# A change to a kernel

A Trainium2 kernel in Tile. Each change is traced through the code before it is run; then its result is given, and at the end why.

## The inputs

From the reference program:

~~~python
D_MODEL = 2048
BATCH = 1
SEQ = 256
DEPTH = 1
N_META = 16
BLOCK_Q = 128
D_MIX = D_MODEL
D_ATTN = D_MIX // 2
D_CONV = D_MIX - D_ATTN
ATTN_HEAD_DIM = 128
N_ATTN_HEADS = D_ATTN // ATTN_HEAD_DIM
CONV_GROUP_DIM = 128
N_CONV_GROUPS = D_CONV // CONV_GROUP_DIM
GROUP_DIM = 128
N_GROUPS = D_MIX // GROUP_DIM
CONV_WIDTH = 3
D_FF = -(-8 * D_MODEL // (3 * 256)) * 256
D_IN = 3 * D_ATTN + 3 * D_CONV + N_ATTN_HEADS
EPS = 1e-6
NEG = -1e30
GRID_W = 64
CTX_LEN = 256
MLA_HEADS = 8
MLA_NOPE = 128
MLA_ROPE = 64
MLA_V = 128
MLA_Q_RANK = 512
MLA_KV_RANK = 512
MLA_SCALE = (MLA_NOPE + MLA_ROPE) ** -0.5
ROPE_BASE = 10000.0
NA_HEADS = 4
NA_HEAD_DIM = 128
NA_KH = 8
NA_KW = 16
NA_SCALE = NA_HEAD_DIM ** -0.5
FN_GROUPS = 4
FN_CH = 128
MLA_WIDTH = MLA_HEADS * MLA_V
NA_WIDTH = NA_HEADS * NA_HEAD_DIM
FN_WIDTH = FN_GROUPS * FN_CH
MIX_WIDTH = MLA_WIDTH + NA_WIDTH + FN_WIDTH
IN_SPLITS = (MLA_Q_RANK, MLA_KV_RANK, MLA_ROPE, NA_WIDTH, NA_WIDTH, NA_WIDTH, FN_WIDTH)
def setup_inputs(seed=0):
    out = dict(first_inputs(seed))
    for name, value in second_inputs(seed + 1).items():
        if name != "x":
            out[name + "_2"] = value
    return out
def setup_inputs(seed=0):
    import zlib
    import numpy as np
    out = dict(_drawn_inputs(seed))
    spreads = {}
    factors = {'out_gain': 3.505,
     'norm_ffn': 4.808,
     'final_norm': 2.731,
     'g_attn_2': 8.0,
     'g_ffn_2': 4.315,
     'g_q_2': 8.0,
     'g_kv_2': 8.0,
     'na_rpb_2': 8.0,
     'conv_b_2': 4.97,
     'g_final_2': 2.781}
    for name, (base, spread) in spreads.items():
        noise = np.random.default_rng([zlib.crc32(name.encode()), seed]).standard_normal(out[name].shape)
        drawn = base * np.exp(spread * noise) if base else spread * noise
        out[name] = __import__('jax').numpy.asarray(drawn.astype(out[name].dtype))
    for name, factor in factors.items():
        out[name] = (out[name] * factor).astype(out[name].dtype)
    return out
~~~

## The kernel

This version passes the check below. Parts that the changes do not touch are left out, as marked.

~~~python
from contextlib import ExitStack
import numpy as np
import concourse.bacc as bacc
import concourse.bass as bass
import concourse.tile as tile
from concourse import mybir
from concourse.bass_utils import run_bass_kernel_spmd
F32 = mybir.dt.float32
F32R = mybir.dt.float32r
AF = mybir.ActivationFunctionType
ALU = mybir.AluOpType
AX = mybir.AxisListType
P = 128
D = 2048
KT = 16
S = 256
NM = 16
TX = S + NM
# ... lines 19 to 21 left out
NAS = 128 ** -0.5
MLAS = 192 ** -0.5
THIRDS = [(0, 16), (16, 30), (30, 44)]
LN_EXP = "natural_log_exp_and_others"
# ... lines 26 to 32 stand in the diff
def _cols():
    o = 0
    for name, n in (
        ("norm_mix", 16), ("out_gain", 16), ("norm_ffn", 16), ("final_norm", 16), ("g_attn", 16),
        ("g_ffn", 16), ("g_final", 16), ("g_q", 4), ("g_kv", 4), ("conv_w", 24), ("conv_w_2", 264),
        ("conv_b_2", 88), ("b_mod", 96), ("b_f", 1),
    ):
        COLS[name] = o
# ... lines 41 to 52 stand in the diff
        self.w_pool = ctx.enter_context(tc.tile_pool(name="wsplit", bufs=self.BUFS))
        self.hook = hook
        self.order = {n: [] for n in PHASES}
        self.pos = 0
        self.loaded = 0
        self.prepped = 0
        self.raw = {}
        self.units = {}
    def load(self, n):
        while self.loaded < min(n, len(self.drams)):
            name, c = self.drams[self.loaded]
            t = self.raw_pool.tile([P, U, P], F32, tag="raw", name="raw")
            self.nc.sync.dma_start(out=t, in_=self.dr[name][c])
            self.raw[self.loaded] = t
            self.loaded += 1
    def prep(self, u):
        while self.prepped <= min(u, len(self.drams) - 1):
            v = self.prepped
            self.load(v + 1)
            src = self.raw.pop(v)
# ... lines 73 to 79 stand in the diff
            self.prepped += 1
            self.hook()
    def take(self, key, look=None):
# ... lines 83 to 86 left out
        wh, wl = self.units[u]
        return wh, wl, i
    def pad(self):
        while self.pos % U:
            self.order[self.drams[self.pos // U][0]].append(None)
# ... lines 92 to 98 stand in the diff
    pp = ctx.enter_context(tc.tile_pool(name="pp", bufs=3, space=bass.MemoryType.PSUM))
    ps2 = ctx.enter_context(tc.tile_pool(name="ps2", bufs=2, space=bass.MemoryType.PSUM))
    ps1 = ctx.enter_context(tc.tile_pool(name="ps1", bufs=1, space=bass.MemoryType.PSUM))
    tasks = []
    def tick():
        for g in list(tasks):
            try:
# ... lines 106 to 111 stand in the diff
    def pj():
        return pp.tile([P, 512], F32, tag="pj", name="pj")
# ... lines 114 to 186 stand in the diff
        o = COLS[name] + i
        return cols[:, o:o + n]
# ... lines 189 to 194 stand in the diff
            tl, i = self.t[k]
            return tl[:, i, 0, a:b]
        def l(self, k, a=None, b=None):
            tl, i = self.t[k]
            return tl[:, i, 1, a:b]
    def slots_a(n):
        return Act([
            (big.tile([P, 8, 2, n], F32R, tag="A1", name="A1"), 8),
            (big.tile([P, 4, 2, n], F32R, tag="A2a", name="A2a"), 4),
            (big.tile([P, 4, 2, n], F32R, tag="A2b", name="A2b"), 4),
        ])
    def slots_b(n):
        return Act([
            (big.tile([P, 8, 2, n], F32R, tag="B1", name="B1"), 8),
            (big.tile([P, 8, 2, n], F32R, tag="B2", name="B2"), 8),
        ])
    def split_from(act, k, src):
# ... lines 212 to 219 stand in the diff
    def proj(keys, act, ks, a, b, mid=None):
        pss = [pj() for _ in keys]
# ... lines 222 to 229 stand in the diff
        for k in range(nk):
            if taken is None:
                tk = [ws.take((w, k, c0 + c)) for c in range(4)]
            else:
                tk = taken[k]
            wh, wl, i = tk[0]
            assert i % 4 == 0
            for t, ps in zip(toks, pss):
                xh, xl = act.h(k, P * t, P * t + P), act.l(k, P * t, P * t + P)
# ... lines 239 to 242 left out
    def po(shape=(P, 512)):
        return ps1.tile(list(shape), F32, tag="po", name="po")
    def rsqrt(v, out):
        t = st([P, v.shape[-1]], "gt")
        A.activation(out, v, AF.Ln)
        A.activation(out, out, AF.Exp, scale=-0.5)
        A.activation(t, out, AF.Square)
        V.scalar_tensor_tensor(out=t, in0=t, scalar=-0.5, in1=v, op0=ALU.mult, op1=ALU.mult)
        V.scalar_tensor_tensor(out=out, in0=t, scalar=1.5, in1=out, op0=ALU.add, op1=ALU.mult)
    def rstd_of(ps, n, out):
        v = st([P, out.shape[-1]], "gv")
        V.tensor_scalar(v, ps, 1.0 / n, EPS, op0=ALU.mult, op1=ALU.add)
# ... lines 255 to 260 stand in the diff
        A.activation(h, resid[:, k, :], AF.Copy, scale=g)
# ... lines 262 to 299 stand in the diff
        z, t, s = (ft[:, i, :] for i in range(3))
# ... lines 301 to 309 stand in the diff
        V.tensor_tensor(s, s, t, op=ALU.mult)
        V.tensor_tensor(w, s, s, op=ALU.mult)
# ... lines 312 to 317 stand in the diff
            out=csum[0][:, 256:], in0=q, scalar=-2.0, in1=z, op0=ALU.mult, op1=ALU.add
        )
        step, cur = 1, 0
        while step < TX:
            a, b = csum[cur], csum[1 - cur]
# ... lines 323 to 338 stand in the diff
            ps = ps2.tile([P, 512], F32, tag="S", name="S")
            T.matmul(ps[:, :n], lhsT=q[:, P * i:P * i + P], rhs=k[:, :n], start=True, stop=False)
            T.matmul(ps[:, :n], lhsT=sel[:, P * h:P * h + P], rhs=cs[:, 256:256 + n], start=False, stop=True)
            sc.append(ps)
# ... lines 343 to 347 left out
        prob = []
        nm = st([P, 2], "nm")
# ... lines 350 to 358 left out
        for i, n in ((0, 144), (1, TX)):
            A.activation(
                prob[i], prob[i], AF.Exp, bias=nm[:, i:i + 1], scale=-1.0, accum_out=l[:, i:i + 1]
            )
        V.reciprocal(l, l)
# ... lines 364 to 369 stand in the diff
        T.transpose(t0[:, 128:256], prob[1][:, 16:144], ident)
        T.transpose(t0[:, 256:384], prob[1][:, 144:272], ident)
        T.transpose(t1[0:16, 0:128], prob[0][:, 0:16], ident)
        T.transpose(t1[0:16, 128:256], prob[1][:, 0:16], ident)
# ... lines 374 to 378 left out
        ps = po()
# ... lines 380 to 383 left out
        sq = st([P, S], "s1c")
# ... lines 385 to 389 left out
        V.scalar_tensor_tensor(out=q, in0=ps[:, :S], scalar=NAS, in1=rstd[:, NM:], op0=ALU.mult, op1=ALU.mult)
# ... lines 391 to 395 left out
    def first_group():
        pss = [pj() for _ in range(3)]
        keys = [("w_in_f", 0), ("w_in", 0), ("w_in", 8)]
        rng = [(0, TX), (NM, TX), (0, TX)]
# ... lines 400 to 504 stand in the diff
                V.tensor_tensor(acc2, acc2, sq, op=ALU.add)
    ctx_state = {}
    def mod_finish_a():
        for t, n in ((modx, 96), (modc, 32)):
# ... lines 509 to 514 left out
    def mod_finish_b():
        V.tensor_tensor(modx[:, 0, 32:96], modx[:, 0, 32:96], modx[:, 1, 32:96], op=ALU.add)
        V.tensor_tensor(modx[:, 0, 32:96], modx[:, 0, 32:96], col("b_mod", 32, 64), op=ALU.add)
        V.scalar_tensor_tensor(
# ... lines 519 to 535 stand in the diff
        for g in range(4):
            t = st([P, 4, S], "n4") if g else ca
            G.dma_start(out=t, in_=d["ctxT"][:, 4 * g:4 * g + 4, :])
            A.activation(t, t, AF.Square)
# ... lines 540 to 545 left out
        ps = po()
        T.matmul(ps[:, :S], lhsT=ones, rhs=ca[:, 0, :], start=True, stop=True)
        rc = st([P, S], "gr")
        rstd_of(ps[:, :S], D, rc)
        yield
        ch = slots_b(S)
        ctx_state["h"] = ch
# ... lines 553 to 595 stand in the diff
        r2 = st([P, S], "gr")
# ... lines 597 to 602 stand in the diff
        rstd_of(t, D, r2)
        yield
        for g in range(4):
            for i in range(4):
                k = 4 * g + i
                V.scalar_tensor_tensor(
# ... lines 609 to 615 stand in the diff
    kr = st([P, 512], "kr")
    ckvc = st([P, 4, S], "m4")
    def kn(h):
# ... lines 619 to 621 left out
    ch = ctx_state["h"]
    dftl = st([P, 2, 2, S], "ca")
    G.dma_start(out=dftl, in_=d["dftl"])
    cb = st([P, 4, S], "cb")
    rope, wfn = cb[:, 0:2, :], cb[:, 2:4, :].rearrange("p a (b c) -> p (a b) c", c=P)
    G.dma_start(out=rope, in_=d["rope"])
    G.dma_start(out=wfn, in_=d["w_fnet"])
    cc = st([P, 3 * P], "cc")
    perm, dftc = cc[:, 0:P], cc[:, P:]
# ... lines 631 to 669 stand in the diff
    def y2_split(tl, i, src):
        h = tl[:, i, 0, :]
        A.copy(h, src)
        V.tensor_tensor(tl[:, i, 1, :], src, h.bitcast(F32), op=ALU.subtract)
    def softmax_tail(prob, l):
# ... lines 675 to 681 stand in the diff
            for t in range(2):
                for qi in range(2):
                    kt = 2 * half + t
                    T.transpose(
                        tp[:, 256 * t + P * qi:256 * t + P * qi + P], prob[qi][:, P * kt:P * kt + P], ident
                    )
            pt = st([P, 512], "s2b")
            if half == 0:
                A.copy(pt, tp)
# ... lines 691 to 697 stand in the diff
                ps[:, :S], lhsT=vsl(kt), rhs=pts[kt // 2][:, 256 * (kt % 2):256 * (kt % 2) + 256],
                start=kt == 0, stop=kt == 3,
            )
        y2_split(tl, i, ps[:, :S])
# ... lines 702 to 707 stand in the diff
        prob = []
        for qi in range(2):
            ps = ps2.tile([P, 512], F32, tag="S", name="S")
            T.matmul(ps, lhsT=qn[:, h, P * qi:P * qi + P], rhs=kn(h), start=True, stop=True)
            p = pr[:, qi, :]
            V.tensor_tensor_reduce(p, ps, p, -1.0, -NEG * 10, ALU.add, ALU.min, nm[:, qi:qi + 1])
            A.activation(p, p, AF.Exp, bias=nm[:, qi:qi + 1], scale=-1.0, accum_out=l[:, qi:qi + 1])
# ... lines 715 to 730 stand in the diff
                T.matmul(
                    ps[:, :S], lhsT=xc[:, t, cs_, :], rhs=dftl[:, t, cs_, :], start=n == 0, stop=n == 3
# ... lines 733 to 741 stand in the diff
        for g in gens:
            yield from g
            yield
    for c in range(4):
        ps = proj([("qn", c)], xh, ALLK, 0, S)[0]
        A.activation(qn[:, c, :], ps[:, :S], AF.Copy, scale=NAS)
    for c in range(4):
        ps = proj([("kn", c)], xh, ALLK, 0, S)[0]
# ... lines 750 to 778 stand in the diff
        t = st([P, S], "s1c")
# ... lines 780 to 791 stand in the diff
        if g == 0:
            t0 = big.tile([P, 4, 512], F32, tag="A2b", name="vm0")
            vm[g] = [t0[:, t, :] for t in range(4)]
        else:
            t2 = [st([P, 2, 512], "m%d" % i) for i in (2, 3)]
            vm[g] = [t2[t // 2][:, t % 2, :] for t in range(4)]
        for pair in range(2):
            pss = proj_nat("uv", ckvn, 4, (2 * pair, 2 * pair + 1), 4 * g, taken=tk)
            for i, ps in enumerate(pss):
                if i == 0:
# ... lines 802 to 809 stand in the diff
        mx = st([P, 2], "mx")
        nm = st([P, 2], "nm")
        l = st([P, 2], "ll")
        prob = []
        for qi in range(2):
            ps = ps2.tile([P, 512], F32, tag="S", name="S")
            T.matmul(ps, lhsT=q[:, P * qi:P * qi + P], rhs=k, start=True, stop=False)
            T.matmul(ps, lhsT=qr[e:e + 64, P * qi:P * qi + P], rhs=kr[e:e + 64, :], start=False, stop=True)
            V.tensor_reduce(mx[:, qi:qi + 1], ps, axis=AX.X, op=ALU.max)
            V.tensor_scalar(nm[:, qi:qi + 1], mx[:, qi:qi + 1], -MLAS, None, op0=ALU.mult)
            p = pr[:, qi, :]
            A.activation(p, ps, AF.Exp, bias=nm[:, qi:qi + 1], scale=MLAS, accum_out=l[:, qi:qi + 1])
            prob.append(p)
# ... lines 823 to 875 stand in the diff
        w = [col("conv_w_2", 88 * j + c) for j in range(3)]
        A.activation(y, ps[:, :S], AF.Identity, scale=w[1], bias=col("conv_b_2", c))
        V.scalar_tensor_tensor(
            out=y[:, 1:], in0=ps[:, 0:S - 1], scalar=w[0], in1=y[:, 1:], op0=ALU.mult, op1=ALU.add
# ... lines 880 to 884 left out
    first = True
    for ti, (f0, f1) in enumerate(THIRDS):
# ... lines 887 to 889 left out
        while i < len(lst):
            n = 3 if first else 1
            first = False
            keys = [("w_up2", c) for c in lst[i:i + n]]
            pss = proj(keys, hf2, ALLK, 0, S)
# ... lines 895 to 903 left out
        last = ti == 2
        for j in range(KT):
# ... lines 906 to 908 left out
            V.scalar_tensor_tensor(
                out=xr[:, j, :], in0=ps[:, :S], scalar=modx[:, 0, 80 + j:81 + j], in1=xr[:, j, :],
                op0=ALU.mult, op1=ALU.add,
            )
# ... lines 913 to 919 stand in the diff
    T.matmul(ps[:, :S], lhsT=ones, rhs=acc[:, :S], start=True, stop=True)
    r = st([P, S], "gr")
    rstd_of(ps[:, :S], D, r)
# ... lines 923 to 946 left out
def _constants():
# ... lines 948 to 954 left out
    sel = np.zeros((8, 8, P), np.float32)
    for h in range(8):
        sel[h, h] = -1.0
# ... lines 958 to 981 left out
def _na_bias(rpb):
# ... lines 983 to 987 left out
    rc = np.where(inside, w[None, :] - w[:, None] + 15, 0)
# ... lines 989 to 996 left out
):
# ... lines 998 to 1000 left out
    cols = np.zeros((P, NCOLS), np.float32)
# ... lines 1002 to 1015 left out
    for nm, a in (("c_bc", c_2), ("cc_bc", c_ctx_2)):
# ... lines 1017 to 1046 left out
~~~

## The check

Each version is built for the chip and then run in the instruction-level simulator with its race detector on. The run must end, and the outputs must be finite and agree with the reference within bounds. A version can fail by a data race, a semaphore race, a deadlock, NaN or inf, wrong values, a read of memory that it has not written, or a refusal by the build. The simulator fills memory that was never written with NaN and refuses most reads of bytes that still belong to an earlier tile. Tile gives a tile its slot at its first write; tiles of one tag take their slots in the order in which the code first writes them, while other ready work may be reordered; a deadlock over slots is found when the kernel is built.

## Change 1, to the kernel above

~~~diff
--- before.py
+++ after.py
@@ -26,7 +26,7 @@
 U = 8
 BUFS = {
     "m0": 1, "m1": 1, "m2": 1, "m3": 1, "m4": 1, "m5": 1, "n4": 3, "s2a": 2, "s2b": 2, "s1a": 2, "s1b": 2,
-    "s1c": 2, "gr": 2, "gv": 1, "gt": 1, "kr": 1, "nm": 2, "ll": 2, "mx": 2, "ca": 1, "cb": 1, "cc": 1,
+    "s1c": 3, "gr": 2, "gv": 1, "gt": 1, "kr": 1, "nm": 2, "ll": 2, "mx": 2, "ca": 1, "cb": 1, "cc": 1,
 }
 PHASES = {"w1": 130, "w2": 264, "w3": 122, "w4": 264}
 COLS = {}
@@ -41,12 +41,40 @@
         o += n
     return o
 NCOLS = _cols()
+class Meter:
+    def __init__(self, engine, cost):
+        self.engine, self.cost, self.t = engine, cost, 0.0
+    def __getattr__(self, name):
+        f = getattr(self.engine, name)
+        def call(*args, **kw):
+            self.t += self.cost(name, args, kw)
+            return f(*args, **kw)
+        return call
+def _free(ap):
+    n = 1
+    for x in ap.shape[1:]:
+        n *= x
+    return n
+def _dve_cost(name, args, kw):
+    out = args[0] if args else kw["out"]
+    if name == "memset":
+        return 0.0
+    n = _free(args[1]) if name == "tensor_reduce" else _free(out)
+    return 65 + n / (1.92 if name == "tensor_scalar" else 0.96)
+def _pe_cost(name, args, kw):
+    rhs = kw.get("rhs", args[1] if len(args) > 1 else None)
+    n = _free(rhs)
+    if name == "transpose":
+        return 110.0
+    if rhs.dtype == F32R:
+        return 213.0 if n < 256 else 2 + n / 2.4
+    return 8 + 4 * n / 2.4
 class Stream:
     RAW = 4
     BUFS = 4
     LOOK = 3
-    def __init__(self, nc, ctx, tc, drams, hook):
-        self.nc = nc
+    def __init__(self, nc, vector, ctx, tc, drams, hook):
+        self.nc, self.vector = nc, vector
         self.drams = [(n, c) for n, cnt in PHASES.items() for c in range(cnt)]
         self.dr = drams
         self.raw_pool = ctx.enter_context(tc.tile_pool(name="wraw", bufs=self.RAW))
@@ -73,7 +101,7 @@
             wh = self.w_pool.tile([P, U, P], F32R, tag="wh", name="wh")
             wl = self.w_pool.tile([P, U, P], F32R, tag="wl", name="wl")
             self.nc.scalar.copy(wh, src)
-            self.nc.vector.tensor_tensor(wl, src, wh.bitcast(F32), op=ALU.subtract)
+            self.vector.tensor_tensor(wl, src, wh.bitcast(F32), op=ALU.subtract)
             self.units[v] = (wh, wl)
             self.units.pop(v - self.BUFS, None)
             self.load(v + 1 + self.RAW)
@@ -92,7 +120,7 @@
             self.pos += 1
 def body(tc, d, ctx):
     nc = tc.nc
-    V, A, T, G = nc.vector, nc.scalar, nc.tensor, nc.gpsimd
+    V, A, T, G = Meter(nc.vector, _dve_cost), nc.scalar, Meter(nc.tensor, _pe_cost), nc.gpsimd
     const = ctx.enter_context(tc.tile_pool(name="const", bufs=1))
     big = ctx.enter_context(tc.tile_pool(name="big", bufs=1))
     scr = ctx.enter_context(tc.tile_pool(name="scr", bufs=1))
@@ -106,6 +134,12 @@
                 next(g)
             except StopIteration:
                 tasks.remove(g)
+    def go(g):
+        if next(g, tasks) is not tasks:
+            tasks.append(g)
+    def drain_until(act, k):
+        while k not in act.done:
+            tick()
     def drain():
         while tasks:
             tick()
@@ -114,73 +148,80 @@
     def st(shape, tag, dt=F32):
         return scr.tile(shape, dt, tag=tag, name=tag, bufs=BUFS[tag])
     MODW = 1024
-    mod = {"credit": 0.0, "rate": 0.0, "i": 0, "ld": 0}
+    mod = {"i": 0, "ld": 0, "on": False, "ln": True}
     mod_list = [("A", kh, ct) for kh in range(2) for ct in range(32)]
     mod_list += [("B", kh, ct) for kh in range(2) for ct in range(32, 96)]
     mod_raw = {}
     mod_bc = {}
     modx = const.tile([P, 2, 96], F32, name="modx")
     modc = const.tile([P, 2, 32], F32, name="modc")
-    def mod_load():
-        while mod["ld"] < min(mod["i"] + 3, len(mod_list)):
-            _, kh, ct = mod_list[mod["ld"]]
-            t = st([P, MODW], "m%d" % (mod["ld"] % 3))
-            G.dma_start(out=t, in_=d["w_mod"][kh, ct])
-            mod_raw[mod["ld"]] = t
-            mod["ld"] += 1
-    def mod_steps():
-        i = mod["i"]
-        if i >= len(mod_list):
-            return
-        sec, kh, ct = mod_list[i]
+    def mod_load_one():
+        sec, kh, ct = mod_list[mod["ld"]]
         if (sec, kh) not in mod_bc:
             mod_bc.clear()
             t = st([P, MODW], "m3")
             G.dma_start(out=t, in_=d["c_bc"][kh])
-            A.activation(t, t, AF.Silu)
             tt = None
             if sec == "A":
                 tt = st([P, MODW], "m4")
                 G.dma_start(out=tt, in_=d["cc_bc"][kh])
-                A.activation(tt, tt, AF.Silu)
             mod_bc[sec, kh] = (t, tt)
-            if mod["ln"]:
-                A.preload_act_table_set(LN_EXP)
-        mod_load()
-        t, tt = mod_bc[sec, kh]
-        raw = mod_raw.pop(i)
-        if sec == "A":
-            junk = st([P, MODW], "m5", mybir.dt.bfloat16)
-            V.tensor_tensor_reduce(junk, raw, tt, 1.0, 0.0, ALU.mult, ALU.add, modc[:, kh, ct:ct + 1])
-            yield
-        V.tensor_tensor_reduce(raw, raw, t, 1.0, 0.0, ALU.mult, ALU.add, modx[:, kh, ct:ct + 1])
-        mod["i"] += 1
-        mod_load()
-        yield
+        t = st([P, MODW], "m%d" % (mod["ld"] % 3))
+        G.dma_start(out=t, in_=d["w_mod"][kh, ct])
+        mod_raw[mod["ld"]] = t
+        mod["ld"] += 1
+    def mod_load():
+        i = mod["i"]
+        while mod["ld"] < min(i + 3, len(mod_list)) and mod_list[mod["ld"]][:2] == mod_list[i][:2]:
+            mod_load_one()
     def mod_gen():
         while mod["i"] < len(mod_list):
-            yield from mod_steps()
-    mod["ln"] = True
+            i = mod["i"]
+            sec, kh, ct = mod_list[i]
+            mod_load()
+            t, tt = mod_bc[sec, kh]
+            if i == 0 or mod_list[i - 1][:2] != (sec, kh):
+                yield
+                yield
+                A.activation(t, t, AF.Silu)
+                if tt is not None:
+                    A.activation(tt, tt, AF.Silu)
+                if mod["ln"]:
+                    A.preload_act_table_set(LN_EXP)
+                yield
+            raw = mod_raw.pop(i)
+            if sec == "A":
+                junk = st([P, MODW], "m5", mybir.dt.bfloat16)
+                V.tensor_tensor_reduce(junk, raw, tt, 1.0, 0.0, ALU.mult, ALU.add, modc[:, kh, ct:ct + 1])
+                yield
+            V.tensor_tensor_reduce(raw, raw, t, 1.0, 0.0, ALU.mult, ALU.add, modx[:, kh, ct:ct + 1])
+            mod["i"] += 1
+            if mod["i"] < len(mod_list):
+                mod_load()
+            yield
     mod["gen"] = mod_gen()
     def mod_one():
         next(mod["gen"], None)
     def hook():
-        mod["credit"] += mod["rate"]
-        while mod["credit"] >= 1.0:
-            mod["credit"] -= 1.0
-            mod_one()
-    ws = Stream(nc, ctx, tc, d, hook)
+        tick()
+        V.t = max(V.t, T.t - 3000)
+        if mod["on"] and mod["i"] < len(mod_list):
+            while V.t + 1000 < T.t and mod["i"] < len(mod_list):
+                t = V.t
+                mod_one()
+                if V.t == t:
+                    break
+    ws = Stream(nc, V, ctx, tc, d, hook)
     cols = const.tile([P, NCOLS], F32, name="cols")
-    A.dma_start(out=cols, in_=d["cols"])
+    A.preload_act_table_set(LN_EXP)
+    nc.sync.dma_start(out=cols, in_=d["cols"])
     resid = const.tile([P, KT, TX], F32, name="resid")
     xr = resid[:, :, NM:TX]
     for g in range(4):
-        A.dma_start(out=resid[:, 4 * g:4 * g + 4, :], in_=d["xT"][:, 4 * g:4 * g + 4, :])
-        if g == 0:
-            ws.load(1)
-    ws.load(ws.RAW)
+        nc.sync.dma_start(out=resid[:, 4 * g:4 * g + 4, :], in_=d["xT"][:, 4 * g:4 * g + 4, :])
+        ws.load(g + 1)
     ident = const.tile([P, P], F32, name="ident")
-    A.dma_start(out=ident, in_=d["ident"])
+    nc.sync.dma_start(out=ident, in_=d["ident"])
     ones = const.tile([P, P], F32, name="ones")
     V.memset(ones, 1.0)
     def col(name, i, n=1):
@@ -189,6 +230,7 @@
     class Act:
         def __init__(self, parts):
             self.t = []
+            self.done = set()
             for tl, n in parts:
                 self.t += [(tl, i) for i in range(n)]
         def h(self, k, a=None, b=None):
@@ -212,8 +254,10 @@
         h = act.h(k)
         A.copy(h, src)
         V.tensor_tensor(act.l(k), src, h.bitcast(F32), op=ALU.subtract)
+        act.done.add(k)
     def mm3(out, tk, act, k, a, b, start, stop):
         wh, wl, i = tk
+        assert k in act.done
         T.matmul(out, lhsT=wh[:, i, :], rhs=act.h(k, a, b), start=start, stop=False)
         T.matmul(out, lhsT=wh[:, i, :], rhs=act.l(k, a, b), start=False, stop=False)
         T.matmul(out, lhsT=wl[:, i, :], rhs=act.h(k, a, b), start=False, stop=stop)
@@ -222,8 +266,8 @@
         for n, k in enumerate(ks):
             for (w, c), ps in zip(keys, pss):
                 mm3(ps[:, :b - a], ws.take((w, k, c)), act, k, a, b, n == 0, n == len(ks) - 1)
-            if mid is not None and n == mid[0]:
-                mid[1]()
+            if mid is not None:
+                mid(n)
         return pss
     def proj_nat(w, act, nk, toks, c0, look=None, taken=None):
         pss = [pj() for _ in toks]
@@ -255,6 +299,7 @@
         rsqrt(v, out)
     h1 = slots_b(TX)
     acc = const.tile([P, 512], F32, name="acc")
+    accs = st([P, TX], "s2b")
     def x_prep(k):
         g = col("norm_mix", k)
         h = h1.h(k)
@@ -262,38 +307,43 @@
         V.scalar_tensor_tensor(
             out=h1.l(k), in0=resid[:, k, :], scalar=g, in1=h.bitcast(F32), op0=ALU.mult, op1=ALU.subtract
         )
+        h1.done.add(k)
+        x = resid[:, k, :]
         if k == 0:
-            G.tensor_tensor(acc[:, :TX], resid[:, k, :], resid[:, k, :], op=ALU.mult)
+            G.tensor_tensor(acc[:, :TX], x, x, op=ALU.mult)
+        elif k < 10:
+            sq = st([P, TX], "s1c")
+            G.tensor_tensor(sq, x, x, op=ALU.mult)
+            G.tensor_tensor(acc[:, :TX], acc[:, :TX], sq, op=ALU.add)
+        elif k == 10:
+            A.activation(accs, x, AF.Square)
         else:
-            sq = st([P, TX], "s1c")
-            G.tensor_tensor(sq, resid[:, k, :], resid[:, k, :], op=ALU.mult)
-            G.tensor_tensor(acc[:, :TX], acc[:, :TX], sq, op=ALU.add)
+            sq = st([P, TX], "s1b")
+            A.activation(sq, x, AF.Square)
+            V.tensor_tensor(accs, accs, sq, op=ALU.add)
     rstds = st([P, 2, TX], "kr")
     rstd, rstd_sq = rstds[:, 0, :], rstds[:, 1, :]
     def x_stat():
         ps = po()
-        T.matmul(ps[:, :TX], lhsT=ones, rhs=acc[:, :TX], start=True, stop=True)
+        T.matmul(ps[:, :TX], lhsT=ones, rhs=accs, start=True, stop=False)
+        T.matmul(ps[:, :TX], lhsT=ones, rhs=acc[:, :TX], start=False, stop=True)
         rstd_of(ps[:, :TX], D, rstd)
         A.activation(rstd_sq, rstd, AF.Square)
-    A.preload_act_table_set(LN_EXP)
     for k in range(KT):
         x_prep(k)
-        if k == 1:
-            ws.prep(0)
-        if k == 4:
-            ws.prep(1)
-        if k == 8:
-            ws.prep(2)
+        if k in (0, 2, 5):
+            ws.prep(ws.prepped)
     masks = st([P, 144 + TX], "cc")
-    A.dma_start(out=masks, in_=d["masks"])
+    nc.sync.dma_start(out=masks, in_=d["masks"])
     mask0, mask1 = masks[:, 0:144], masks[:, 144:]
     sel = st([8, 8 * P], "ca")
-    A.dma_start(out=sel, in_=d["sel"])
+    nc.sync.dma_start(out=sel, in_=d["sel"])
     csums = st([8, 2, 256 + TX], "cb")
     csum = [csums[:, 0, :], csums[:, 1, :]]
     V.memset(csums[:, :, 0:256], 0.0)
     y1 = slots_a(S)
     ALLK = list(range(KT))
+    cs_box = {}
     def f_evac(ps):
         ft = st([8, 3, TX], "n4")
         fw = st([8, 2, TX], "n4")
@@ -301,9 +351,11 @@
         w, q = fw[:, 0, :], fw[:, 1, :]
         V.tensor_tensor(z, ps[0:8, :TX], rstd[0:8, :], op=ALU.mult)
         V.tensor_scalar(z, z, col("b_f", 0)[0:8], None, op0=ALU.add)
+        yield
         A.activation(t, z, AF.Abs)
         A.activation(t, t, AF.Tanh, scale=0.5)
         A.preload_act_table_set(LN_EXP)
+        yield
         V.tensor_scalar(s, t, 3.0, None, op0=ALU.add)
         V.reciprocal(s, s)
         V.tensor_scalar(t, t, -1.0, 1.0, op0=ALU.mult, op1=ALU.add)
@@ -312,6 +364,7 @@
         V.tensor_scalar(q, w, 1.0 / 17.0, None, op0=ALU.mult)
         for i in range(7, 0, -1):
             V.scalar_tensor_tensor(out=q, in0=q, scalar=1.0 / (2 * i + 1), in1=w, op0=ALU.add, op1=ALU.mult)
+        yield
         V.scalar_tensor_tensor(out=q, in0=q, scalar=1.0, in1=s, op0=ALU.add, op1=ALU.mult)
         V.tensor_scalar(z, z, 0.0, None, op0=ALU.min)
         V.scalar_tensor_tensor(
@@ -323,16 +376,24 @@
             V.tensor_tensor(b[:, 256:], a[:, 256:], a[:, 256 - step:256 + TX - step], op=ALU.add)
             step *= 2
             cur = 1 - cur
-        return csum[cur]
+            if step == 16:
+                yield
+        cs_box["t"] = csum[cur]
     def gnorm(z, sq, j):
+        yield
         yield
         ps = po()
         T.matmul(ps[:, :S], lhsT=ones, rhs=sq, start=True, stop=True)
         r = st([P, S], "gr")
         rstd_of(ps[:, :S], P, r)
+        yield
         V.scalar_tensor_tensor(out=z, in0=z, scalar=col("out_gain", j), in1=r, op0=ALU.mult, op1=ALU.mult)
         split_from(y1, j, z)
-    def attn1(h, q, hd, cs):
+    def attn1(h, q, hd):
+        while "t" not in cs_box:
+            yield
+        yield
+        cs = cs_box["t"]
         k, vt = hd[:, 0:TX], hd[:, TX:2 * TX]
         sc = []
         for i, n in ((0, 144), (1, TX)):
@@ -364,6 +425,7 @@
         for i, n in ((0, 144), (1, TX)):
             V.tensor_scalar(prob[i], prob[i], l[:, i:i + 1], None, op0=ALU.mult)
         yield
+        yield
         t0 = ps2.tile([P, 512], F32, tag="T", name="T0")
         t1 = ps2.tile([P, 512], F32, tag="T", name="T1")
         T.transpose(t0[:, 0:128], prob[0][:, 16:144], ident)
@@ -400,105 +462,116 @@
         for k in ALLK:
             for (w, c), (a, b), ps in zip(keys, rng, pss):
                 mm3(ps[:, :b - a], ws.take((w, k, c)), h1, k, a, b, k == 0, k == KT - 1)
-            if k == 14:
+            if k == 13:
                 x_stat()
         return pss
-    mod["rate"] = 0.5
     pf, pq, pk = first_group()
     q = q_evac(pq)
-    cs = f_evac(pf)
     hd = head_tile()
     kv_evac(pk, hd[:, 0:TX])
+    go(f_evac(pf))
+    mod["on"] = True
     for h in range(8):
         if h > 0:
             q = q_evac(proj([("w_in", h)], h1, ALLK, NM, TX)[0])
-            tick()
             hd = head_tile()
             kv_evac(proj([("w_in", 8 + h)], h1, ALLK, 0, TX)[0], hd[:, 0:TX])
-            tick()
         kv_evac(proj([("w_in", 16 + h)], h1, ALLK, 0, TX)[0], hd[:, TX:2 * TX])
-        tasks.append(attn1(h, q, hd, cs))
-        tick()
-    def conv1(j):
+        go(attn1(h, q, hd))
+    def conv_mix(ps, gc, u, y, box, j):
+        V.tensor_tensor(u, ps[:, :258], gc, op=ALU.mult)
+        V.tensor_tensor(u, u, rstd_sq[:, 14:TX], op=ALU.mult)
+        yield
+        A.activation(y, u[:, 2:258], AF.Copy, scale=col("conv_w", 16 + j))
+        yield
+        V.scalar_tensor_tensor(out=y, in0=u[:, 1:257], scalar=col("conv_w", 8 + j), in1=y, op0=ALU.mult, op1=ALU.add)
+        V.scalar_tensor_tensor(out=y, in0=u[:, 0:256], scalar=col("conv_w", j), in1=y, op0=ALU.mult, op1=ALU.add)
+        V.tensor_tensor(y, y, rstd[:, NM:], op=ALU.mult)
+        box.append(y)
+    def conv_out(ps, box, j):
+        while not box:
+            yield
+        y = box[0]
+        z = st([P, S], "s1b")
+        sq = st([P, S], "s1c")
+        V.tensor_tensor(z, ps[:, :S], y, op=ALU.mult)
+        yield
+        A.activation(sq, z, AF.Square)
+        yield from gnorm(z, sq, 8 + j)
+    for j in range(8):
         ps = proj([("w_in", 32 + j)], h1, ALLK, 14, TX)[0]
         cv = st([P, 3, TX], "n4")
         gc, u, y = cv[:, 0, :258], cv[:, 1, :258], cv[:, 2, :S]
         A.copy(gc, ps[:, :258])
-        tick()
-        ps = proj([("w_in", 40 + j)], h1, ALLK, 14, TX)[0]
-        V.tensor_tensor(u, ps[:, :258], gc, op=ALU.mult)
-        V.tensor_tensor(u, u, rstd_sq[:, 14:TX], op=ALU.mult)
-        A.activation(y, u[:, 2:258], AF.Copy, scale=col("conv_w", 16 + j))
-        V.scalar_tensor_tensor(out=y, in0=u[:, 1:257], scalar=col("conv_w", 8 + j), in1=y, op0=ALU.mult, op1=ALU.add)
-        V.scalar_tensor_tensor(out=y, in0=u[:, 0:256], scalar=col("conv_w", j), in1=y, op0=ALU.mult, op1=ALU.add)
-        V.tensor_tensor(y, y, rstd[:, NM:], op=ALU.mult)
-        tick()
-        ps = proj([("w_in", 24 + j)], h1, ALLK, NM, TX)[0]
-        z = st([P, S], "s1b")
-        sq = st([P, S], "s1c")
-        V.tensor_tensor(z, ps[:, :S], y, op=ALU.mult)
-        A.activation(sq, z, AF.Square)
-        tasks.append(gnorm(z, sq, 8 + j))
-        next(tasks[-1])
-    for j in range(8):
-        conv1(j)
-        if j < 7:
-            tick()
+        box = []
+        go(conv_mix(proj([("w_in", 40 + j)], h1, ALLK, 14, TX)[0], gc, u, y, box, j))
+        go(conv_out(proj([("w_in", 24 + j)], h1, ALLK, NM, TX)[0], box, j))
     ws.pad()
     hf = slots_b(S)
-    def res_stat(j, first):
-        sq = st([P, S], "s1c")
-        A.activation(sq, xr[:, j, :], AF.Square)
+    def acc_add(sq, first):
         if first:
             V.tensor_copy(acc[:, :S], sq)
         else:
             V.tensor_tensor(acc[:, :S], acc[:, :S], sq, op=ALU.add)
     def out1_evac(ps, j):
         V.tensor_tensor(xr[:, j, :], xr[:, j, :], ps[:, :S], op=ALU.add)
+        yield
         g = col("norm_ffn", j)
         h = hf.h(j)
+        sq = st([P, S], "s1c")
         A.activation(h, xr[:, j, :], AF.Copy, scale=g)
+        A.activation(sq, xr[:, j, :], AF.Square)
+        yield
         V.scalar_tensor_tensor(
             out=hf.l(j), in0=xr[:, j, :], scalar=g, in1=h.bitcast(F32), op0=ALU.mult, op1=ALU.subtract
         )
-        res_stat(j, j == 0)
-    mod["rate"] = 1.0
+        hf.done.add(j)
+        acc_add(sq, j == 0)
     def groups_first(n, first):
         yield list(range(first))
         for j in range(first, n):
             yield [j]
-    def last_gnorm():
-        drain()
     for js in groups_first(KT, 3):
-        mid = (4, last_gnorm) if len(js) > 1 else None
+        mid = (lambda n: drain() if n == 14 else None) if len(js) > 1 else None
         pss = proj([("w_out", j) for j in js], y1, ALLK, 0, S, mid)
         for j, ps in zip(js, pss):
-            out1_evac(ps, j)
+            go(out1_evac(ps, j))
     ws.pad()
     rf = st([P, S], "kr")
     def ffn1_stat():
         ps = po()
         T.matmul(ps[:, :S], lhsT=ones, rhs=acc[:, :S], start=True, stop=True)
         rstd_of(ps[:, :S], D, rf)
-    def g_evac(ps):
-        t = st([P, S], "s1b")
+    def g_evac(ps, g):
+        t = g["t"] = st([P, S], "s1b")
         V.tensor_tensor(t, ps[:, :S], rf, op=ALU.mult)
+        yield
         A.activation(t, t, AF.Silu)
+        yield
         V.tensor_tensor(t, t, rf, op=ALU.mult)
-        return t
+        g["done"] = True
     def u_evac(ps, g, act, i):
+        while "done" not in g:
+            yield
+        g = g["t"]
         V.tensor_tensor(g, ps[:, :S], g, op=ALU.mult)
-        split_from(act, i, g)
-    mod["rate"] = 0.72
+        yield
+        h = act.h(i)
+        A.copy(h, g)
+        yield
+        V.tensor_tensor(act.l(i), g, h.bitcast(F32), op=ALU.subtract)
+        act.done.add(i)
     mod["ln"] = False
     act = slots_a(S)
     acc2 = acc
     def down1_evac(ps, j, last):
         V.tensor_tensor(xr[:, j, :], xr[:, j, :], ps[:, :S], op=ALU.add)
         if last:
+            yield
             sq = st([P, 512], "s2a")
             A.activation(sq[:, 0:S], xr[:, j, :], AF.Square)
             A.activation(sq[:, S:], xr[:, j, :], AF.Square, scale=col("final_norm", j))
+            yield
             if j == 0:
                 V.tensor_copy(acc2, sq)
             else:
@@ -519,17 +592,23 @@
             out=modx[:, 1, 64:80], in0=modx[:, 0, 64:80], scalar=1.0, in1=col("g_ffn", 0, 16),
             op0=ALU.add, op1=ALU.mult,
         )
-    def norm_group(src, r, gt, go, sht, sho, dst, g):
+    def norm_group(src, r, gt, go_, sht, sho, dst, g):
         t = st([P, 4, S], "n4")
         rb = r.unsqueeze(1).to_broadcast([P, 4, S])
         V.tensor_tensor(t, src, rb, op=ALU.mult)
+        yield
         for i in range(4):
             k = 4 * g + i
             A.activation(
                 t[:, i, :], t[:, i, :], AF.Identity,
-                scale=gt[:, go + k:go + k + 1], bias=sht[:, sho + k:sho + k + 1],
+                scale=gt[:, go_ + k:go_ + k + 1], bias=sht[:, sho + k:sho + k + 1],
             )
-            split_from(dst, k, t[:, i, :])
+            A.copy(dst.h(k), t[:, i, :])
+        yield
+        for i in range(4):
+            k = 4 * g + i
+            V.tensor_tensor(dst.l(k), t[:, i, :], dst.h(k).bitcast(F32), op=ALU.subtract)
+            dst.done.add(k)
     def ctx_prep():
         mod_finish_a()
         ca = st([P, 4, S], "n4")
@@ -553,43 +632,46 @@
         for g in range(4):
             t = st([P, 4, S], "n4")
             G.dma_start(out=t, in_=d["ctxT"][:, 4 * g:4 * g + 4, :])
-            norm_group(t, rc, modc[:, 1, :], 0, modc[:, 0, :], 0, ch, g)
-            yield
+            yield
+            yield from norm_group(t, rc, modc[:, 1, :], 0, modc[:, 0, :], 0, ch, g)
     first = True
     for ti, (f0, f1) in enumerate(THIRDS):
+        act.done.clear()
         lst = [(w, f) for f in range(f0, f1) for w in ("w_gate", "w_up")]
         g = None
         i = 0
         while i < len(lst):
             n = 3 if first else 1
-            mid = (8, ffn1_stat) if first else None
+            mid = (lambda n: ffn1_stat() if n == 8 else None) if first else None
             first = False
             keys = lst[i:i + n]
             pss = proj(keys, hf, ALLK, 0, S, mid)
             for (w, f), ps in zip(keys, pss):
                 if w == "w_gate":
-                    g = g_evac(ps)
+                    g = {}
+                    go(g_evac(ps, g))
                 else:
-                    u_evac(ps, g, act, f - f0)
+                    go(u_evac(ps, g, act, f - f0))
             i += n
-            tick()
         last = ti == 2
         if last:
             while mod["i"] < len(mod_list):
                 mod_one()
             A.preload_act_table_set(LN_EXP)
-            tasks.append(ctx_prep())
+            go(ctx_prep())
         for j in range(KT):
             ps = pj()
             for k in range(f0, f1):
+                if k == f1 - 1 and j == 0:
+                    drain_until(act, k - f0)
                 mm3(ps[:, :S], ws.take(("w_down", k, j)), act, k - f0, 0, S, k == f0, k == f1 - 1)
-            down1_evac(ps, j, last)
-            tick()
-    drain()
+            go(down1_evac(ps, j, last))
     ws.pad()
     mod_finish_b()
     xh = slots_a(S)
     def x2_norm():
+        for _ in range(4):
+            yield
         ps = po()
         T.matmul(ps, lhsT=ones, rhs=acc2, start=True, stop=True)
         r1 = st([P, S], "gr")
@@ -597,6 +679,7 @@
         v2 = st([P, S], "s1a")
         V.tensor_copy(v2, ps[:, S:])
         rstd_of(ps[:, :S], D, r1)
+        yield
         t = st([P, S], "s1a")
         V.tensor_tensor(t, r1, r1, op=ALU.mult)
         V.tensor_tensor(t, t, v2, op=ALU.mult)
@@ -609,7 +692,8 @@
                     out=xr[:, k, :], in0=xr[:, k, :], scalar=col("final_norm", k), in1=r1,
                     op0=ALU.mult, op1=ALU.mult,
                 )
-            norm_group(xr[:, 4 * g:4 * g + 4, :], r2, modx[:, 1, :], 0, modx[:, 0, :], 0, xh, g)
+            yield
+            yield from norm_group(xr[:, 4 * g:4 * g + 4, :], r2, modx[:, 1, :], 0, modx[:, 0, :], 0, xh, g)
             yield
     kns = [st([P, 2, 512], "m%d" % i) for i in range(2)]
     vns = [st([P, 2, 512], "m%d" % i) for i in (2, 3)]
@@ -631,39 +715,34 @@
     G.dma_start(out=perm, in_=d["perm"])
     G.dma_start(out=dftc, in_=d["dftc"])
     tasks.append(x2_norm())
-    def sum_sq4(src, n):
-        ps = po()
+    def lat_norm(src, gain):
         sq = st([P, 4, S], "n4")
         A.activation(sq, src, AF.Square)
+        yield
         V.tensor_tensor(sq[:, 0:2, :], sq[:, 0:2, :], sq[:, 2:4, :], op=ALU.add)
         V.tensor_tensor(sq[:, 0, :], sq[:, 0, :], sq[:, 1, :], op=ALU.add)
+        yield
+        yield
+        ps = po()
         T.matmul(ps[:, :S], lhsT=ones, rhs=sq[:, 0, :], start=True, stop=True)
-        return ps
-    def lat_norm(src, gain, dst, tag):
-        ps = sum_sq4(src, 4)
         r = st([P, S], "gr")
         rstd_of(ps[:, :S], 512, r)
+        yield
         for i in range(4):
             V.scalar_tensor_tensor(
                 out=src[:, i, :], in0=src[:, i, :], scalar=col(gain, i), in1=r, op0=ALU.mult, op1=ALU.mult
             )
-            if dst is not None:
-                dst(i)
-    tick()
     for c in range(4):
         ps = proj([("kn", c)], ch, ALLK, 0, S)[0]
         A.copy(kn(c)[:, S:], ps[:, :S])
-        tick()
     for c in range(4):
         ps = proj([("ckv", c)], ch, ALLK, 0, S)[0]
         A.copy(ckvc[:, c, :], ps[:, :S])
-        tick()
     ps = proj([("kr", 0)], ch, ALLK, 0, S)[0]
     A.copy(kr[:, S:], ps[:, :S])
-    lat_norm(ckvc, "g_kv", None, "c")
     for t, ps in enumerate(proj_nat("vn", ch, KT, (0, 1), 0)):
         A.copy(vn(2 + t), ps)
-    drain()
+    go(lat_norm(ckvc, "g_kv"))
     mla_in = big.tile([P, 16, S], F32, tag="B1", name="mla_in")
     qn, fx, cq, ckv = (mla_in[:, 4 * i:4 * i + 4, :] for i in range(4))
     y2b = big.tile([P, 8, 2, S], F32R, tag="B2", name="y2b")
@@ -675,7 +754,7 @@
         V.reciprocal(l, l)
         for i in range(2):
             V.tensor_scalar(prob[i], prob[i], l[:, i:i + 1], None, op0=ALU.mult)
-    def pv(prob, vsl, tl, i):
+    def pv(prob, vsl, tl, i, gap=2):
         pts = []
         for half in range(2):
             tp = ps2.tile([P, 512], F32, tag="T", name="T0")
@@ -691,7 +770,8 @@
             else:
                 V.tensor_copy(pt, tp)
             pts.append(pt)
-        yield
+        for _ in range(gap):
+            yield
         ps = po()
         for kt in range(4):
             T.matmul(
@@ -702,6 +782,7 @@
     def na_head(h):
         pr = st([P, 2, 512], "n4")
         G.dma_start(out=pr, in_=d["na_bias"][h])
+        yield
         yield
         nm = st([P, 2], "nm")
         l = st([P, 2], "ll")
@@ -715,16 +796,17 @@
             prob.append(p)
         softmax_tail(prob, l)
         yield
+        yield
         yield from pv(prob, lambda t: vn(t)[:, P * h:P * h + P], y2b, h)
     def fourier(g):
         x = fx[:, g, :]
         ps = ps2.tile([P, 512], F32, tag="S", name="S")
         for t in range(2):
             T.matmul(ps[:, 256 * t:256 * t + 256], lhsT=x[:, P * t:P * t + P], rhs=dftc, start=True, stop=True)
-        xc = st([P, 2, 2, P], "s2a")
+        xc = st([P, 2, 2, P], "n4")
         A.copy(xc.rearrange("p a b c -> p (a b c)"), ps)
         yield
-        ps = po()
+        ps = pj()
         n = 0
         for t in range(2):
             for cs_ in range(2):
@@ -733,9 +815,9 @@
                 )
                 n += 1
         sp = st([P, S], "s1c")
-        A.copy(sp, ps[:, :S])
-        yield
-        ps = po()
+        V.tensor_copy(sp, ps[:, :S])
+        yield
+        ps = ps2.tile([P, 512], F32, tag="T", name="T0")
         T.matmul(ps[:, :S], lhsT=wfn[:, g, :], rhs=sp, start=True, stop=True)
         y2_split(y2b, 4 + g, ps[:, :S])
     def seq(*gens):
@@ -750,29 +832,15 @@
         A.copy(kn(c)[:, :S], ps[:, :S])
     for t, ps in enumerate(proj_nat("vn", xh, KT, (0, 1), 0)):
         A.copy(vn(t), ps)
-    tasks.append(seq(na_head(0), na_head(1), na_head(2), na_head(3)))
+    go(seq(*(na_head(h) for h in range(4))))
+    for c in range(4):
+        ps = proj([("ckv", c)], xh, ALLK, 0, S)[0]
+        A.copy(ckv[:, c, :], ps[:, :S])
+    go(lat_norm(ckv, "g_kv"))
     for c in range(4):
         ps = proj([("cq", c)], xh, ALLK, 0, S)[0]
         A.copy(cq[:, c, :], ps[:, :S])
-        tick()
-    for c in range(4):
-        ps = proj([("ckv", c)], xh, ALLK, 0, S)[0]
-        A.copy(ckv[:, c, :], ps[:, :S])
-        tick()
-    ps = proj([("kr", 0)], xh, ALLK, 0, S)[0]
-    A.copy(kr[:, :S], ps[:, :S])
-    tick()
-    for c in range(4):
-        ps = proj([("fx", c)], xh, ALLK, 0, S)[0]
-        A.copy(fx[:, c, :], ps[:, :S])
-        tick()
-    ckvt = big.tile([P, 4, 2, 512], F32R, tag="A1", name="ckvn")
-    cqt = big.tile([P, 4, 2, S], F32R, tag="A2a", name="cqn")
-    ckvn, cqn = Act([(ckvt, 4)]), Act([(cqt, 4)])
-    def half_split(tl, i, a, src):
-        h = tl[:, i, 0, a:a + S]
-        A.copy(h, src)
-        V.tensor_tensor(tl[:, i, 1, a:a + S], src, h.bitcast(F32), op=ALU.subtract)
+    go(lat_norm(cq, "g_q"))
     def rope_apply(dst, raw):
         ps = po()
         T.matmul(ps[:, :S], lhsT=perm, rhs=raw, start=True, stop=True)
@@ -780,12 +848,38 @@
         V.tensor_tensor(t, ps[:, :S], rope[:, 1, :], op=ALU.mult)
         V.tensor_tensor(dst, raw, rope[:, 0, :], op=ALU.mult)
         V.tensor_tensor(dst, dst, t, op=ALU.add)
-    lat_norm(ckv, "g_kv", lambda i: half_split(ckvt, i, 0, ckv[:, i, :]), "x")
+    ps = proj([("kr", 0)], xh, ALLK, 0, S)[0]
+    A.copy(kr[:, :S], ps[:, :S])
+    for c in range(4):
+        ps = proj([("fx", c)], xh, ALLK, 0, S)[0]
+        A.copy(fx[:, c, :], ps[:, :S])
+    rope_apply(kr[:, :S], kr[:, :S])
+    four = [fourier(g) for g in range(4)]
+    for g in four[:2]:
+        next(g)
+    ckvt = big.tile([P, 4, 2, 512], F32R, tag="A1", name="ckvn")
+    cqt = big.tile([P, 4, 2, S], F32R, tag="A2a", name="cqn")
+    ckvn, cqn = Act([(ckvt, 4)]), Act([(cqt, 4)])
+    ckvn.done |= {0, 1, 2, 3}
+    cqn.done |= {0, 1, 2, 3}
+    def half_split(tl, i, a, src):
+        h = tl[:, i, 0, a:a + S]
+        A.copy(h, src)
+        V.tensor_tensor(tl[:, i, 1, a:a + S], src, h.bitcast(F32), op=ALU.subtract)
     for i in range(4):
+        half_split(ckvt, i, 0, ckv[:, i, :])
         half_split(ckvt, i, S, ckvc[:, i, :])
-    lat_norm(cq, "g_q", lambda i: half_split(cqt, i, 0, cq[:, i, :]), "q")
-    rope_apply(kr[:, :S], kr[:, :S])
-    tasks.append(seq(*(fourier(g) for g in range(4))))
+        next(four[i % 2], None)
+        if i == 1:
+            for g in four[2:]:
+                next(g)
+    for i in range(4):
+        half_split(cqt, i, 0, cq[:, i, :])
+        next(four[i % 2 + 2], None)
+    drain()
+    for g in four:
+        for _ in g:
+            pass
     vm = [None, None]
     def v_half(g):
         tk = [[ws.take(("uv", k, 4 * g + c), look=2 if k > 1 else None) for c in range(4)] for k in range(4)]
@@ -802,8 +896,12 @@
                     A.copy(vm[g][2 * pair + i], ps)
                 else:
                     V.tensor_copy(vm[g][2 * pair + i], ps)
-            tick()
     y2a_box = {}
+    slow = []
+    def tick_slow():
+        for g in list(slow):
+            if next(g, slow) is slow:
+                slow.remove(g)
     def mla_head(h, q, qr, k):
         e = 64 * (h % 2)
         pr = st([P, 2, 512], "n4")
@@ -823,53 +921,61 @@
         softmax_tail(prob, l)
         yield
         v = vm[h // 4]
-        yield from pv(prob, lambda t: v[t][:, P * (h % 4):P * (h % 4) + P], y2a_box["t"], h)
+        yield from pv(prob, lambda t: v[t][:, P * (h % 4):P * (h % 4) + P], y2a_box["t"], h, 1)
     KQ = list(range(4))
+    y2a_box["t"] = big.tile([P, 8, 2, S], F32R, tag="B1", name="y2a")
     qr = None
+    v_half(0)
     for h in range(8):
-        if h % 4 == 0:
-            v_half(h // 4)
-            if h == 0:
-                drain()
-                y2a_box["t"] = big.tile([P, 8, 2, S], F32R, tag="B1", name="y2a")
+        if h == 3:
+            v_half(1)
         if h % 2 == 0:
             ps = proj([("uqr", h // 2)], cqn, KQ, 0, S)[0]
             qr = st([P, S], "s1b")
             A.copy(qr, ps[:, :S])
-            tick()
-            rope_apply(qr, qr)
         ps = proj([("uqn", h)], cqn, KQ, 0, S)[0]
         q = st([P, S], "s1a")
         A.copy(q, ps[:, :S])
-        tick()
         ps = proj([("uk", h)], ckvn, KQ, 0, 512)[0]
         k_ = st([P, 512], "s2a")
         V.tensor_copy(k_, ps)
-        tick()
-        tasks.append(mla_head(h, q, qr, k_))
-        tick()
+        if h % 2 == 0:
+            rope_apply(qr, qr)
+        tick_slow()
+        slow.append(mla_head(h, q, qr, k_))
     ws.pad()
     y2 = Act([(y2a_box["t"], 8), (y2b, 8)])
+    y2.done |= set(range(16))
     K2 = list(range(8, 16)) + list(range(8))
     def out2_evac(ps, j):
         V.scalar_tensor_tensor(
             out=xr[:, j, :], in0=ps[:, :S], scalar=modx[:, 0, 32 + j:33 + j], in1=xr[:, j, :],
             op0=ALU.mult, op1=ALU.add,
         )
-        res_stat(j, j == 0)
+        yield
+        sq = st([P, S], "s1c")
+        A.activation(sq, xr[:, j, :], AF.Square)
+        yield
+        acc_add(sq, j == 0)
+    def out2_mid(n):
+        if n in (1, 5, 9):
+            tick_slow()
+        if n == 9:
+            assert not slow
     for js in groups_first(KT, 3):
-        mid = (1, drain) if len(js) > 1 else None
-        pss = proj([("w_out2", j) for j in js], y2, K2, 0, S, mid)
+        pss = proj([("w_out2", j) for j in js], y2, K2, 0, S, out2_mid if len(js) > 1 else None)
         for j, ps in zip(js, pss):
-            out2_evac(ps, j)
+            go(out2_evac(ps, j))
     ws.pad()
     hf2 = slots_a(S)
+    drain()
     ps = po()
     T.matmul(ps[:, :S], lhsT=ones, rhs=acc[:, :S], start=True, stop=True)
     r = st([P, S], "gr")
     rstd_of(ps[:, :S], D, r)
     for g in range(4):
-        norm_group(xr[:, 4 * g:4 * g + 4, :], r, modx[:, 1, :], 64, modx[:, 0, :], 48, hf2, g)
+        for _ in norm_group(xr[:, 4 * g:4 * g + 4, :], r, modx[:, 1, :], 64, modx[:, 0, :], 48, hf2, g):
+            pass
     act2 = slots_b(S)
     def conv_evac(ps, c, tag):
         y = st([P, S], tag)
@@ -913,7 +1019,9 @@
             if last:
                 if j == 0:
                     A.preload_act_table_set(LN_EXP)
-                res_stat(j, j == 0)
+                sq = st([P, S], "s1c")
+                A.activation(sq, xr[:, j, :], AF.Square)
+                acc_add(sq, j == 0)
                 A.activation(xr[:, j, :], xr[:, j, :], AF.Copy, scale=col("g_final", j))
     ws.pad()
     ps = po()
~~~

### Trace

1. The diff in order.
   - `"s1c": 2` becomes 3, adding one slot of at most 272 fp32 (1088 bytes per partition).
   - `Meter` wraps V and T; `Stream` receives V.
   - `go`, `drain_until` and `tick` appear, and `hook` now ticks the tasks.
   - The mod loader (m0 to m5) is split so that loads stay inside one section.
   - `cols`, `xT`, `ident`, `masks` and `sel` move to the sync queue.
   - `Act.done` is added, with an assert in `mm3`.
   - `accs` (tag s2b) takes squares for k >= 10. `x_stat` uses two matmuls, at k == 13.
   - `f_evac`, `gnorm`, `attn1`, conv, out1, the FFN evacuations, `norm_group` and `lat_norm` become staged generators.
   - The `drain()` before `mod_finish_b` goes.
   - `fourier` uses n4, pj and T. MLA heads run on a `slow` list, and out2 steps them at n = 1, 5, 9.

2. Meter. `_dve_cost` takes `args[0] if args else kw["out"]`, and every printed V call has one of the two. `T.transpose(t0, x, ident)` has `args[1]`, and matmuls carry `rhs=`. `__getattr__` fires only for missing names, so `V.t` stays a plain number. The same instructions are issued.

3. Statistics of x. Does `accs` get a write before its first read? At k = 10, `A.activation(accs, x, AF.Square)` writes all 272 columns, and k = 11..15 add to it. `acc` gets k = 0..9. `x_stat` opens with `start=True, stop=False` on accs and closes with acc, one group over the same columns. The Trainium skill's PSUM page says a matmul without first_mm adds where the bit is set, so the total covers 16 tiles.

4. Mod loader. At i = 0, `mod_load` loads bc into m3 and m4, then raws 0, 1, 2 into m0, m1, m2. After item 0, i = 1 and item 3 goes to m0, whose reader is already issued. At i = 31 nothing of the next section loads. After item 31, i = 32 clears `mod_bc` and writes m3 after its last read. The silu step runs before any use. The break on unchanged `V.t` ends the hook loop at an idle step. Before the last third the `while` finishes all 192 items.

5. Ticks per projection: a unit holds 8 takes, so 16 takes give 2 ticks. f_evac: go, t1 tanh, t2, t3 up to `step == 16`, t4 sets `cs_box`. attn1(0) starts at t2, sees the box at t4 and scores at t5. q(2) and hd(2) are written near t10, after the score step. The two n4 tiles of f_evac are finished by t4, before attn1 scores. Parts of attn1 and `head_tile` are left out, so the last read of hd is not countable exactly.

6. Convolutions. conv_mix needs 2 ticks after its go, and the third projection supplies 2. conv_out either reads y at once or waits on `box`, holding one pj of three. Its z (s1b) lives about 4 ticks while j advances every 6, so two slots suffice. For w_out, `drain()` runs after n = 14, so k = 15 is in `done`. k = 14 had 6 ticks of conv 7 plus about 5 in the group.

7. out1. Three evacuations start together; on the next tick each writes an s1c tile, three tiles, released on the following tick. Would a third tile wait for a slot whose reader comes later? With 3 slots, no. Earlier tasks were drained at n = 14. acc is completed two ticks after j = 15, and `ffn1_stat` at n == 8 follows 27 takes, hence at least 3 ticks.

8. FFN. First group: g0 and g1 take both s1b slots. t1 silu, t2 done and u0's multiply (u follows g in the list), t3 copy, t4 subtract. The third gate's evacuation comes 32 takes later, after t4, so its slot is free. Later gates are 4 ticks apart. At the end, `drain_until(act, k - f0)` sits before the mm3 of k = f1-1; k = f1-2 finished about 4 ticks before. `act.done.clear()` meets no pending u_evac.

9. Last third: 14 * 16 = 224 takes, 28 ticks. ctx_prep needs about 18 by its printed yields (some lines are left out), so `ctx_state["h"]` exists and rc's gr slot is free. down1_evac j = 15 adds into acc2 two ticks after its go. x2_norm sits four ticks and reads acc2 on the fifth. Does a gr tile clash with r1 and r2? They live until ticks 19 and 20 (4 ticks per group from tick 7). The context projections take 64+64+16+64 = 208 takes, 26 ticks, and `go(lat_norm(ckvc))` follows them. xh is done before the qn projection.

10. Latents and Fourier. lat_norm(ckv) has 8 ticks of cq; lat_norm(cq) has 10 of kr and fx; each needs about 5. At `four[:2]`, n4 holds two xc and at most one na_head `pr`: at most three of three. `next(four[0])` and `next(four[1])` read them before `four[2:]` writes two more, so the peak stays at most three. `drain()` then finishes the NA heads before y2a, on tag B1, is first written; fx, cq and ckv have no later read.

11. MLA. Head h is appended after `tick_slow` of h, so step 1 comes at h+1, step 2 at h+2, step 3 at h+3. q(h) and q(h+1) fill s1a, and k_ fills s2a; both free up before h+2. qr of a pair is last read at the next pair's `tick_slow`, with two s1b slots. In one `tick_slow`, the oldest head's step 3 releases both s2b tiles before the next head's step 2 writes two. Head 7: n = 1, 5, 9 give three steps and the third returns, so `assert not slow` holds. Its y2 tile is read at n = 15, and K2 begins with y2b.

12. `v_half(1)` at h == 3: 16 + 32 = 48 takes since `v_half(0)`, aligned to 8. Two units are held, with look 2 at the second, units u..u+3, four slots. vm[1] takes m2 and m3 after the NA drain; heads 0 to 3 read vm[0] in A2b.

13. out2: s1c again peaks at three, after rope's short use. `drain()` precedes the acc matmul. hf2 runs each norm_group to its end. The final stage's act2 path is left out; `split_from` now adds to `done`.

14. Weighing: no printed line gives an unordered read or an over-full tag. The tightest new accesses are the n4 tiles around `four[:2]`, closed by the `next(four[i % 2], None)` reads before `four[2:]`, and the s1c triple, closed by the third slot. The remaining risk is a slot wait in the unprinted parts of attn1 or ctx_prep, and the SBUF total, which cannot be formed. The forecast is a pass.

Verdict before the run: it passes the check (chance of passing: 77 in 100).

### Result

The version passed the check.

## Why change 1 passed

A near version deadlocked:

~~~text
DeadlockException: Deadlock detected!
Tile m2_4524 (needed by I-4525, InstDMACopy from kernel.py::170) is waiting for a slot of tag 'm2' (without tag= or offset=, a tile's tag is its name) of pool 'scr' (bufs=1); all of that tag's slots are held by m2_4235.
Tile s1c_4380 (needed by I-4382, InstActivation from kernel.py::523) is waiting for a slot of tag 's1c' (without tag= or offset=, a tile's tag is its name) of pool 'scr' (bufs=2); all of that tag's slots are held by s1c_4374, s1c_4377.
[cut]
~~~

From that version to this one:

~~~diff
--- before.py
+++ after.py
@@ -27,5 +27,5 @@
 BUFS = {
     "m0": 1, "m1": 1, "m2": 1, "m3": 1, "m4": 1, "m5": 1, "n4": 3, "s2a": 2, "s2b": 2, "s1a": 2, "s1b": 2,
-    "s1c": 2, "gr": 2, "gv": 1, "gt": 1, "kr": 1, "nm": 2, "ll": 2, "mx": 2, "ca": 1, "cb": 1, "cc": 1,
+    "s1c": 3, "gr": 2, "gv": 1, "gt": 1, "kr": 1, "nm": 2, "ll": 2, "mx": 2, "ca": 1, "cb": 1, "cc": 1,
 }
 PHASES = {"w1": 130, "w2": 264, "w3": 122, "w4": 264}
~~~

The change runs `out1_evac` as staged tasks. Three start together after the first `w_out` group. After its first yield each takes `sq = st([P, S], "s1c")` and squares into it. `acc_add(sq, j == 0)`, its only reader, stands behind the next yield, so one pass of `tick` opens three `s1c` tiles before any reader is written. `"s1c": 3` gives each a slot.

The near version differs only in `"s1c": 2`. Its message names the cause: s1c_4380, needed by activation I-4382, waits while s1c_4374 and s1c_4377 hold both slots. The spacing of three ids fits one tile and two activations, as in `out1_evac`. `out2_evac` has one activation per tile. Counting from the hunk header `+462`, line 523 of the message is `A.activation(sq, xr[:, j, :], AF.Square)` in `out1_evac`, so the site is certain.

The likely cycle comes from the code. The next tick runs only after `prep` has issued `self.nc.scalar.copy(wh, src)` and the Vector subtraction for `wl`. With ScalarE stopped at the third square, that `wh` is not written, `wl` waits for it, and the first `acc_add` stands behind `wl` on VectorE. `with tc.manual_schedule():`, in the lines left out, keeps each engine to the written order. The m2 wait is likely a consequence, since the reduction that reads the held raw tile is VectorE work too.

The rule, from the check and the message: a tile waits until a slot of its tag is released, and a cycle stops the build. `out2_evac` opens three as well.

On a chip. No chip run of this version is shown, and a pass in the simulator leaves that open.

The trace in hindsight. The forecast was right. Step 7 decided it: it counts "three tiles, released on the following tick" and closes the wait with the third slot, which the near version's message confirms. It does not follow why a missing slot would close a cycle through `wh` and `wl`. Step 14 ranks the `n4` tiles ahead of this one, and no run tests that ranking. These three details are false, none of which bears on the verdict. Step 1 lists `tick` among what appears, but it stood in the kernel before. Step 1 also says that `gnorm` and `attn1` become generators, but both already were and gained yields. Step 4 puts the `while` that finishes the mod items before the last third, but it stands inside it, after the gate and up projections and before `w_down`. Step 5 rests on the left-out `head_tile` and parts of `attn1`; step 9 on left-out lines of `ctx_prep`; step 12 on the left-out body of `take`. The pass settles the slot waits and the SBUF total that step 14 left open.

To carry over. When an evacuation is split at yields and several copies advance in the same tick, count the tiles of each tag opened before the stage that holds the first tile's last reader. Compare that with the tag's slots, and check what stands on the same engines between the two stages.
